# A change to a kernel

A Trainium2 kernel in raw Bass. Each change is traced through the code before it is run; then its result is given, and at the end why.

## The inputs

From the reference program:

~~~python
D_MODEL = 1024
BATCH = 1
SEQ = 512
DEPTH = 1
DEC_BATCH = 1
DEC_SEQ = 512
PAST_LEN = 128
CONV_WIDTH = D_MODEL // 2
HYENA_WIDTH = D_MODEL // 2
CONV_KERNEL = 31
SHORT_KERNEL = 3
POS_EMB_DIM = 33
POS_BANDS = (POS_EMB_DIM - 1) // 2
FILTER_FFN = 64
FAST_DECAY_PCT = 0.3
SLOW_DECAY_PCT = 1.5
DECAY_TARGET = 1e-2
N_EXPERTS = 16
EXPERT_D_FF = 1408
CAPACITY_FACTOR = 2
PROJ_COLS = 2 * CONV_WIDTH + 3 * HYENA_WIDTH + 2 * D_MODEL
NORM_EPS = 1e-6
LN_EPS = 1e-5
kernel_name = 'hybrid_conformer_hyena_ec_moe_encoder'
_drawn_inputs = setup_inputs
def setup_inputs(seed: int = 0) -> dict:
    key = jax.random.key(seed)
    ks = iter(jax.random.split(key, 40))
    D, Da, Db, E, F = D_MODEL, CONV_WIDTH, HYENA_WIDTH, N_EXPERTS, EXPERT_D_FF
    def nrm(shape, scale):
        return jax.random.normal(next(ks), shape, jnp.float32) * scale
    return {
        'x_prompt': nrm((BATCH, SEQ, D), 1.0),
        'x_sample': nrm((DEC_BATCH, DEC_SEQ, D), 1.0),
        'norm1_g': 1.0 + nrm((DEPTH, D), 0.02),
        'w_in': nrm((DEPTH, D, PROJ_COLS), D ** -0.5),
        'b_in': nrm((DEPTH, PROJ_COLS), 0.01),
        'conv_dw_w': nrm((DEPTH, CONV_KERNEL, Da), CONV_KERNEL ** -0.5),
        'conv_dw_b': nrm((DEPTH, Da), 0.01),
        'conv_ln_g': 1.0 + nrm((DEPTH, Da), 0.02),
        'conv_ln_b': nrm((DEPTH, Da), 0.01),
        'conv_w_out': nrm((DEPTH, Da, D), Da ** -0.5),
        'conv_b_out': nrm((DEPTH, D), 0.01),
        'hy_short_w': nrm((DEPTH, SHORT_KERNEL, 3 * Db), SHORT_KERNEL ** -0.5),
        'hy_short_b': nrm((DEPTH, 3 * Db), 0.01),
        'hy_f_w1': nrm((DEPTH, POS_EMB_DIM, FILTER_FFN), POS_EMB_DIM ** -0.5),
        'hy_f_b1': nrm((DEPTH, FILTER_FFN), 0.1),
        'hy_f_w2': nrm((DEPTH, FILTER_FFN, FILTER_FFN), FILTER_FFN ** -0.5),
        'hy_f_b2': nrm((DEPTH, FILTER_FFN), 0.1),
        'hy_f_w3': nrm((DEPTH, FILTER_FFN, FILTER_FFN), FILTER_FFN ** -0.5),
        'hy_f_b3': nrm((DEPTH, FILTER_FFN), 0.1),
        'hy_f_w4': nrm((DEPTH, FILTER_FFN, 2 * Db), FILTER_FFN ** -0.5),
        'hy_f_freq': 1.0 + nrm((DEPTH, FILTER_FFN), 0.05),
        'hy_skip': nrm((DEPTH, Db), 1.0),
        'hy_w_out': nrm((DEPTH, Db, D), Db ** -0.5),
        'hy_b_out': nrm((DEPTH, D), 0.01),
        'w_o': nrm((DEPTH, D, D), D ** -0.5),
        'norm2_g': 1.0 + nrm((DEPTH, D), 0.02),
        'router_w': nrm((DEPTH, D, E), D ** -0.5),
        'exp_w_gate': nrm((DEPTH, E, D, F), D ** -0.5),
        'exp_w_up': nrm((DEPTH, E, D, F), D ** -0.5),
        'exp_w_down': nrm((DEPTH, E, F, D), F ** -0.5),
        'norm_f_g': 1.0 + nrm((D,), 0.02),
    }
def setup_inputs(seed=0):
    import zlib
    import numpy as np
    out = dict(_drawn_inputs(seed))
    spreads = {}
    factors = {'norm1_g': 2.69,
     'b_in': 4.506,
     'conv_dw_b': 17.976,
     'conv_ln_g': 16.257,
     'conv_ln_b': 39.128,
     'conv_b_out': 34.919,
     'hy_short_b': 4.666,
     'hy_f_b1': 4.821,
     'hy_f_b2': 4.577,
     'hy_f_b3': 4.121,
     'hy_f_freq': 7.501,
     'hy_b_out': 33.261,
     'norm2_g': 3.578,
     'norm_f_g': 7.625}
    for name, (base, spread) in spreads.items():
        noise = np.random.default_rng([zlib.crc32(name.encode()), seed]).standard_normal(out[name].shape)
        drawn = base * np.exp(spread * noise) if base else spread * noise
        out[name] = __import__('jax').numpy.asarray(drawn.astype(out[name].dtype))
    for name, factor in factors.items():
        out[name] = (out[name] * factor).astype(out[name].dtype)
    return out
~~~

## The kernel

This version passes the check below. Parts that the changes do not touch are left out, as marked.

~~~python
from contextlib import ExitStack
import math
import concourse.bass as bass
from concourse import mybir
P = 128
F32 = mybir.dt.float32
F32R = mybir.dt.float32r
U32 = mybir.dt.uint32
ALU = mybir.AluOpType
ACT = mybir.ActivationFunctionType
AX_X = mybir.AxisListType.X
KB = 1024
# ... lines 13 to 27 left out
def hybrid_encoder_kernel(
# ... lines 29 to 39 left out
    conv_w_out: bass.AP,
    hy_w_out: bass.AP,
# ... lines 42 to 50 left out
):
    L, D = x_prompt.shape
    PROJ = w_in.shape[1]
    DC = conv_w_out.shape[0]
    E, _, F = w_gate.shape
# ... lines 56 to 59 left out
    KD, KC, LT = D // P, DC // P, L // P
# ... lines 61 to 68 left out
    with ctx:
# ... lines 70 to 74 left out
        ONES = at("ones", 2.5, [P, P])
# ... lines 76 to 102 left out
        APAD = at("a_padded", 152, [P, KC, 2, L + 2 * PAD])
        CONV = at("conv_sum", 169, [P, KC, 2, L])
        FF = at("ffn_params", 185, [FFN, ffn.shape[1]])
        ZP = at("zpos", 186, [zpos.shape[0], L])
        FARG = at("sin_argument", 188, [FFN, L])
        FK = at("sin_turns", 190, [FFN, L])
        FH = [at("filter_h1", 192, [FFN, L]), at("filter_h2", 194, [FFN, L]), at("filter_h3", 205.5, [FFN, L])]
# ... lines 110 to 134 left out
        UB = (at("hyena_out_hi", 56, [P, KC, 2, L], F32R), at("hyena_out_lo", 72, [P, KC, 2, L], F32R))
        LNSQ = at("ln_square", 185, [P, 2, L])
        LNRS = at("ln_rstd", 164, [P, 2, L])
        AT = (at("conv_out_hi", 152, [P, KC, 2, L], F32R), at("conv_out_lo", 169, [P, KC, 2, L], F32R))
        OUT_RAW = [at(f"wout_raw{j}", 120 + 2 * j, [P, KC, P]) for j in range(4)]
        OUT_SPLIT = [(at(f"wout_hi{j}", 128 + 4 * j, [P, KC, P], F32R), at(f"wout_lo{j}", 130 + 4 * j, [P, KC, P], F32R))
# ... lines 141 to 171 left out
        PS = ctx.enter_context(nc.psum_tensor("ps", [P, 8, 512], F32))
# ... lines 173 to 181 left out
        ones_set, pads_set = sem("ones_set"), sem("pads_set")
# ... lines 183 to 193 left out
        g_ready, g_stored = sem("g_ready"), sems("g_stored", 2)
        conv_done = sem("conv_done")
# ... lines 196 to 204 left out
        ln_mm, ln_used = sem("ln_mm"), sem("ln_used")
        ln_sq, ln_root, ln_x, at_hi, at_lo = (
            sem("ln_sq"), sem("ln_root"), sem("ln_x"), sem("at_hi"), sem("at_lo"))
        o_landed = sems("o_landed", 4)
        o_hi, o_lo, o_used = sem("o_hi"), sem("o_lo"), sem("o_used")
# ... lines 210 to 228 left out
        def ge(eng, s, value):
            if not isinstance(value, int) or value > 0:
                eng.wait_ge(s, value)
# ... lines 232 to 242 left out
        CONV_SEC = (2, 4, lambda i, j: 2 * i + j // 2 + (KC if j % 2 == 0 else 0))
        HYENA_SEC = (KC, 3, lambda i, j: 2 * KC + (KC, 2 * KC, 0)[j] + i)
        GATE_SEC = (4, 4, lambda i, j: 5 * KC + 4 * i + j)
        SECTIONS = [CONV_SEC, HYENA_SEC, GATE_SEC]
        UNITS = [(s, i, j) for s in range(3) for i in range(SECTIONS[s][0]) for j in range(SECTIONS[s][1])]
        def use_of(s, i, j):
            return sum(n for n, width, _ in SECTIONS[:s] if j < width) + i
        def unit_after(s, i, j):
            if i + 1 < SECTIONS[s][0]:
                return s, i + 1, j
            for t in range(s + 1, 3):
                if j < SECTIONS[t][1]:
# ... lines 255 to 263 left out
        def seq_rows(t):
            src = x_prompt if t < LT else x_sample
            return src[(t % LT) * P:(t % LT + 1) * P, :]
# ... lines 267 to 299 left out
                return 16 * (FIRST.index(n) // RAWS + 1)
            return e * (16 * (NB // RAWS)) + 16 * ((n - SKIPPED) // RAWS + 1)
        def wo_slot(n):
            return n % 4 + (4 if KD <= n < KD + 4 else 0)
        X2T_ORDER = [(h, t - h) for t in range(TT + 1) for h in range(2) if 0 <= t - h < TT]
        def x2T_count(h, t):
            return X2T_ORDER.index((h, t)) + 1
        def load_expert(sp, n, e, count):
            kind, c, k = BODY[n]
            owner = e - 1 if (kind, c) == ("down", 2) else e
            tiles, width = place_of(kind, c, k)
            src, _, _ = src_of(kind, c, k, owner)
            sp.dma_start(EW[count % RAWS][:, 0:tiles, 0:width], src).then_inc(e_landed[count % RAWS], 16)
        @block.sync
        def _(sp):
            sp.dma_start(SM[:], small).then_inc(small_in, 16)
            for t in range(TT):
                sp.dma_start(X[:, t, :], seq_rows(t)).then_inc(x_in[t], 16)
            def load_w(s, i, j):
                c = SECTIONS[s][2](i, j)
                sp.dma_start(RAW[j][:], w_in[:, c * P:(c + 1) * P].rearrange("(k p) n -> p k n", p=P)).then_inc(w_landed[j], 16)
            for j in range(4):
                load_w(0, 0, j)
                if j == 0:
                    sp.dma_start(FF[:], ffn).then_inc(ffn_in, 16)
                    sp.dma_start(ZP[:], zpos).then_inc(zpos_in, 16)
            for s, i, j in UNITS:
                if (s, i, j) == (2, 0, 0):
                    sp.wait_ge(short_done, 3 * KC)
                    sp.wait_ge(vT_mm, 2 * KC)
                    sp.wait_ge(x0_stored, 16 * KC)
                    sp.dma_start(W4[:], ffn_w4).then_inc(w4_in, 16)
                    sp.dma_start(DECAY[:], decay.rearrange("(t p) n -> p t n", p=P)).then_inc(decay_in, 16)
                after = unit_after(s, i, j)
                if after:
                    sp.wait_ge(w_lo, split_count((s, i, j)))
                    load_w(*after)
                if s == 1 and j == 2:
                    sp.wait_ge(short_done, 3 * i + 3)
                    sp.dma_start(x0_dram[i, :, :], SHORTS[0][:].rearrange("p s n -> p (s n)")).then_inc(x0_stored, 16)
                if s == 2 and i == SECTIONS[2][0] - 1 and j % 2:
                    sp.wait_ge(w_lo, len(UNITS) - 3 + j)
                    table = (cosine, sine)[j // 2]
                    sp.dma_start(TABLE_RAW[j // 2][:], table.rearrange("(t p) n -> p t n", p=P)).then_inc(table_in, 16)
                if s == 2:
                    q = 4 * i + j
                    sp.wait_ge(g_ready, q + 1)
                    sp.dma_start(gate_dram[q, :, :], GSTAGE[q % 2][:].rearrange("p s n -> p (s n)")).then_inc(g_stored[q % 2], 16)
            sp.wait_ge(cos_lo, 1)
            sp.dma_start(SKIP[:], hy_skip.to_broadcast([P, DC])).then_inc(skip_in, 16)
            for s in range(2):
                if s == 0:
                    sp.wait_ge(taps_ready, LT)
                else:
                    sp.wait_ge(ub_lo, KC)
                sp.dma_start(X0[:], x0_dram[:, :, s * L:(s + 1) * L].rearrange("k p n -> p k n")).then_inc(x0_in, 16)
# ... lines 356 to 365 stand in the diff
                    sp.wait_ge(y_lo, 4 * LT)
                    for q in range(2):
                        sp.wait_ge(g_stored[q], 16 * KD)
                if dt >= 2:
                    sp.wait_ge(m_lo, dt - 1)
                for n in (2 * dt, 2 * dt + 1):
                    sp.dma_start(GIN[n % 4][:].rearrange("p s n -> p (s n)"),
                                 gate_dram[(n % 2) * KD + dt, :, :]).then_inc(gin_in[n % 4], 16)
            def load_residual(n):
                h, t = n // TT, n % TT
                ge(sp, x2_ready, n - 3)
                sp.dma_start(XRES[n % 4][:], seq_rows(t)[:, h * 512:(h + 1) * 512]).then_inc(gin_in[n % 4], 16)
            for n in range(2 * KD):
                h, k = n // KD, n % KD
                sp.wait_ge(o_lo, 2 * KD + n - 3)
                sp.dma_start(WO_RAW[n % 4][:], w_o[k * P:(k + 1) * P, h * 512:(h + 1) * 512]).then_inc(o_landed[n % 4], 16)
                if n == 3:
                    sp.wait_ge(o_used, 2 * KD)
                    sp.wait_ge(m_lo, KD)
                    sp.dma_start(NG2[:], norm2_g.to_broadcast([P, D])).then_inc(ng2_in, 16)
                    for r in range(4):
                        load_residual(r)
            for count in range(EARLY):
                load_expert(sp, FIRST[count], 0, count)
            for n in range(4, 2 * TT):
                load_residual(n)
            for count, n in enumerate(FIRST):
                if count < EARLY:
                    continue
                if count == EARLY:
                    sp.wait_ge(x2_mm, 2 * TT)
                elif count >= RAWS:
                    sp.wait_ge(e_lo, count - RAWS + 1)
                load_expert(sp, n, 0, count)
                if count == RAWS - 1:
                    sp.wait_ge(logits_mm, TT)
                    sp.dma_start(NGF[:], norm_f_g.to_broadcast([P, D])).then_inc(ngf_in, 16)
            with sp.Fori(1, E) as e:
                for n in range(NB):
                    sp.wait_ge(e_lo, e * NB + (n - SKIPPED - RAWS + 1))
                    load_expert(sp, n, e, n - SKIPPED + NB)
            for n in range(LEAD, LEAD + SKIPPED):
                count = NB * E - SKIPPED + n - LEAD
                sp.wait_ge(e_lo, count - RAWS + 1)
                load_expert(sp, n, E, count)
            sp.wait_ge(added, 16 * E)
            for t in range(TT):
                sp.dma_start(XF[t][:], acc_dram[t * P:(t + 1) * P, :]).then_inc(x_in[t], 16)
            for t in range(TT):
                sp.wait_ge(fin_out, t + 1)
                dst = (y_prompt if t < LT else y_sample)[(t % LT) * P:(t % LT + 1) * P, :]
                sp.dma_start(dst, XO[t % 2][:]).then_inc(fin_stored[t % 2], 16)
            for i in range(2):
                sp.wait_ge(fin_stored[i], 16 * TT // 2)
        @block.gpsimd
        def _(pool):
            nc.gpsimd.memset(ONES[:], 1.0 / DC).then_inc(ones_set, 1)
            nc.gpsimd.memset(EPS[:, 0:1], 1e-6).then_inc(ones_set, 1)
            nc.gpsimd.memset(EPS[:, 1:2], 1e-5).then_inc(ones_set, 1)
            nc.gpsimd.memset(AFFW[:], 0.0).then_inc(ones_set, 1)
# ... lines 426 to 431 left out
            for lt in range(LT):
                h = HF[lt % 2]
                pool.wait_ge(taps_ready, lt + 1)
                ge(pool, eo_lo, lt)
                nc.gpsimd.tensor_tensor(HSUM[:, 0:DC], h[:, 0:DC], h[:, DC:2 * DC], ALU.add).then_inc(eo_sum, 1)
                nc.gpsimd.tensor_tensor(HSUM[:, DC:2 * DC], h[:, DC:2 * DC], h[:, 0:DC], ALU.subtract).then_inc(eo_sum, 1)
            for s in range(2):
                for f in range(LT):
# ... lines 440 to 443 left out
                    if s == 0:
                        pool.wait_ge(ln_root, 2)
                        pool.wait_ge(ln_sq, f + 1)
                        nc.gpsimd.tensor_tensor(CONV[:, f, :, :], CONV[:, f, :, :], LNRS[:], ALU.mult).then_inc(ln_x, 1)
                    else:
                        pool.wait_ge(at_hi, f + 1)
                        nc.gpsimd.tensor_tensor(AT[1][:, f, :, :], CONV[:, f, :, :], AT[0][:, f, :, :].bitcast(F32),
# ... lines 451 to 495 left out
        def _(act):
            steps = Steps(act, a_step)
            def high(out, src, s, **scale):
                nc.scalar.activation(out, src, ACT.Copy, **scale).then_inc(s, 1)
# ... lines 500 to 502 left out
            def hT_high(g):
                s, k = g // KD, g % KD
                act.wait_ge(xT_ready, g + 1)
                high(HT[0][:, k, s * L:(s + 1) * L], PS[:, g % 4, :], hT_hi, scale=col("norm1", k))
# ... lines 507 to 518 left out
            def split_w(s, i, j):
# ... lines 520 to 523 left out
                high(SPLIT[j][0][:], RAW[j][:], w_hi)
# ... lines 525 to 534 left out
            for s, i, j in UNITS:
                c = SECTIONS[s][2](i, j)
                z = PS[:, 2 * j:2 * j + 2, :]
                if s == 0 and j % 2 == 0:
                    ct = 2 * i + j // 2
                    act.wait_ge(w_used, used_count((s, i, j)))
                    ge(act, a_ready, ct - 1)
                    nc.scalar.activation(SIG[ct % 2][:], z, ACT.Sigmoid, bias=col("b_in", c)).then_inc(z_free, 1)
                if s == 1:
                    act.wait_ge(w_used, used_count((s, i, j)))
                    act.wait_ge(pads_set, 4)
                    ge(act, short_done, 3 * (i - 1) + j + 1)
                    nc.scalar.activation(ZPAD[j][:, :, 1:L + 1], z, ACT.Identity, bias=col("b_in", c)).then_inc(z_free, 1)
                    act.wait_ge(z_free, KC + 3 * i + j + 1)
                    if j == 0:
                        ge(act, x0_stored, 16 * i)
                        act.wait_ge(a_ready, KC)
                    if j == 1:
                        ge(act, vT_mm, 2 * i)
                    if j == 2:
                        act.wait_ge(v_ready, i + 1)
                    cc = c - 2 * KC
                    nc.scalar.activation(SHORTS[j % 2][:], ZPAD[j][:, :, 1:L + 1], ACT.Identity, bias=col("short_b", cc),
                                         scale=col("short_w", cc * SHORT + 1)).then_inc(short_mid, 1)
                if s == 2:
                    q = 4 * i + j
                    act.wait_ge(w_used, used_count((s, i, j)))
                    ge(act, g_stored[q % 2], 16 * (q // 2))
                    if q == 0:
                        act.wait_ge(short_done, 3 * KC)
                    nc.scalar.activation(GSTAGE[q % 2][:], z, ACT.Sigmoid, bias=col("b_in", c)).then_inc(g_ready, 1)
                after = unit_after(s, i, j)
                if after:
                    split_w(*after)
                if s == 0 and i == 0 and j < 2:
                    mlp_sine(j + 1)
                if s == 1 and j == 2:
                    for q in range(2):
                        act.wait_ge(vT_mm, 2 * i + q + 1)
                        high(VT[0][:, q * LT:(q + 1) * LT, i * P:(i + 1) * P],
                             PS[:, 6 + q, :].rearrange("p (t n) -> p t n", n=P), vT_hi)
            act.wait_ge(w_used, len(UNITS))
            for n, table in enumerate((COS, SIN)):
                act.wait_ge(table_in, 32)
                high(table[0][:], TABLE_RAW[n][:], table_hi)
            for lt in range(LT):
                act.wait_ge(taps_ready, lt + 1)
                ge(act, norm_mm, lt)
                nc.scalar.activation(HABS[:], HF[lt % 2][:], ACT.Abs).then_inc(abs_ready, 1)
                act.wait_ge(eo_sum, 2 * lt + 2)
                high(EO[0][:, lt, :, :], HSUM[:].rearrange("p (s n) -> p s n", s=2), eo_hi)
            act.wait_ge(norm_mm, LT)
            act.wait_ge(cos_lo, 1)
            nc.scalar.activation(NROW[:], PS[0:1, 6, :], ACT.Copy).then_inc(norm_row, 1)
            act.wait_ge(g_stored[0], 16 * KD)
            act.wait_ge(g_stored[1], 16 * KD)
            for ct in range(KC):
                act.wait_ge(ln_x, ct + 1)
                ge(act, ln_used, ct)
                nc.scalar.activation(LNSQ[:], CONV[:, ct, :, :], ACT.Square).then_inc(ln_sq, 1)
            act.wait_ge(ln_mm, 2)
            act.wait_ge(ones_set, 4)
            nc.scalar.activation(LNRS[:], PS[:, 2:4, :], ACT.Sqrt, bias=EPS[:, 1:2]).then_inc(ln_root, 1)
            def spectrum_high(s, f):
                for part, y in enumerate((YRE, YIM)):
                    act.wait_ge(y_val, 2 * (s * LT + f) + part + 1)
                    if s:
                        act.wait_ge(y_mm, f + 1)
                    high(y[0][:, f, :], YV[part][:], y_hi)
            def hyena_high(s):
# ... lines 605 to 610 stand in the diff
                    if s == 0:
                        act.wait_ge(ln_x, KC + f + 1)
                        steps.then(nc.scalar.activation(CONV[:, f, :, :], CONV[:, f, :, :], ACT.Silu,
                                                        bias=col("ln_b", f), scale=col("ln_g", f)))
# ... lines 615 to 626 stand in the diff
                    act.wait_ge(o_used, 2 * KD + n - 3)
                elif n == 2 * KD - 1:
                    act.wait_ge(x2_mm, TT)
# ... lines 630 to 637 stand in the diff
                for n in (2 * dt + 4, 2 * dt + 5):
                    if n < 2 * KD:
                        split_out(n)
                    else:
                        split_wo(n - 2 * KD)
            def square_rows(h, t):
                n = h * TT + t
                act.wait_ge(x2_ready, n + 1)
                ge(act, x2_sq, n)
                nc.scalar.activation(JUNK2[0][:], X2[:, t, h * 512:(h + 1) * 512], ACT.Square,
                                     accum_out=SUMSQ2[:, t, h:h + 1]).then_inc(x2_sq, 1)
            def x2T_copy(h, t):
                act.wait_ge(x2T_mm, x2T_count(h, t))
                ge(act, logits_mm, t - 1)
                nc.scalar.activation(X2T[t % 2][:, 4 * h:4 * h + 4, :].rearrange("p k n -> p (k n)"),
                                     PS[:, 4 + 2 * (t % 2) + h, :], ACT.Copy).then_inc(x2T_ready, 1)
            for n in range(4, 2 * KD):
                split_wo(n)
            for t in range(TT):
                square_rows(0, t)
            for t in range(TT + 1):
                if t < TT:
                    x2T_copy(0, t)
                if t:
                    x2T_copy(1, t - 1)
                    square_rows(1, t - 1)
                    act.wait_ge(var_ready, TT + t)
                    nc.scalar.activation(RSTD2[:, t - 1:t], RSTD2[:, t - 1:t], ACT.Sqrt, bias=EPS[:, 0:1]).then_inc(roots, 1)
            act.wait_ge(exp_in, 1)
            nc.scalar.activation(AFF[:], AFF[:], ACT.Exp).then_inc(exp_out, 1)
            act.wait_ge(affT_mm, 1)
            nc.scalar.activation(ROWS[0][:], PS[0:48, 3, :], ACT.Copy).then_inc(rows_ready, 1)
            def split_e(n, e, base):
                r, (tiles, width) = slot_of(n, e), place_of(*BODY[n][:2], 0)
                act.wait_ge(e_landed[r], landed_of(n, e))
                ge(act, e_used, base + pos(n, e) - SPLITS + 1)
                q = pos_mod(n, e, SPLITS)
                high(ES[q][0][:, 0:tiles, 0:width], EW[r][:, 0:tiles, 0:width], e_hi)
            def silu(c, e, base):
                last_gate = pos(BODY.index(("gate", c, 1)), e)
                act.wait_ge(e_used, base + last_gate + 1)
                ge(act, hid_ready, NF * e + c)
                w = FC[c][1]
                nc.scalar.activation(SG[:, 0:w], PS[:, 0, 0:w], ACT.Silu).then_inc(silu_ready, 1)
            def hidT_high(c, e, base):
                act.wait_ge(hidT_mm, NF * e + c + 1)
                tiles = FC[c][1] // P
                high(HIDT[0][:, 0:tiles, :].rearrange("p t n -> p (t n)"), PS[:, 6, 0:tiles * P], hidT_hi)
            def xsT_high(e):
                act.wait_ge(xsT_mm, e + 1)
                high(XST[0][:].rearrange("p k n -> p (k n)"), PS[:, 6:8, :].rearrange("p a n -> p (a n)"), xsT_hi)
            def gate_out(e, used):
                for dh in range(2):
                    act.wait_ge(slots_ready, 2)
                    act.wait_ge(e_used, used + dh)
                    ge(act, added, e * 16)
# ... lines 694 to 721 left out
            for q in range(SKIPPED):
# ... lines 723 to 726 left out
                high(ES[count % SPLITS][0][:, 0:tiles, :], EW[count % RAWS][:, 0:tiles, :], e_hi)
# ... lines 728 to 740 left out
        def _(dve):
            steps = Steps(dve, v_step)
            V = nc.vector
            def low(out, src, high_part, s):
                V.tensor_tensor(out, src, high_part.bitcast(F32), ALU.subtract).then_inc(s, 1)
# ... lines 746 to 765 left out
            def split_w(s, i, j):
                dve.wait_ge(w_hi, split_count((s, i, j)))
                low(SPLIT[j][1][:], RAW[j][:], SPLIT[j][0][:], w_lo)
            def conv_taps(ct, taps):
                for tap in taps:
                    src = APAD[:, ct, :, tap:tap + L]
                    w = col("dw_w", ct * TAPS + tap)
                    if tap == 0:
                        ins = V.tensor_scalar(CONV[:, ct, :, :], src, w, col("dw_b", ct), ALU.mult, ALU.add)
                    else:
                        ins = V.scalar_tensor_tensor(CONV[:, ct, :, :], src, w, CONV[:, ct, :, :], ALU.mult, ALU.add)
                    if tap == TAPS - 1:
                        ins.then_inc(conv_done, 1)
# ... lines 779 to 797 left out
            for s, i, j in UNITS:
                c = SECTIONS[s][2](i, j)
                if s == 0 and j % 2 == 1:
                    ct = 2 * i + j // 2
                    dve.wait_ge(w_used, used_count((s, i, j)))
                    dve.wait_ge(z_free, ct + 1)
                    dve.wait_ge(pads_set, 1)
                    V.scalar_tensor_tensor(APAD[:, ct, :, PAD:PAD + L], PS[:, 2 * j:2 * j + 2, :], col("b_in", c),
                                           SIG[ct % 2][:], ALU.add, ALU.mult).then_inc(a_ready, 1)
# ... lines 807 to 822 left out
                if s == 1 and j == 2:
                    for q in range(2):
                        dve.wait_ge(vT_hi, 2 * i + q + 1)
                        low(VT[1][:, q * LT:(q + 1) * LT, i * P:(i + 1) * P],
# ... lines 827 to 834 left out
            low(COS[1][:], TABLE_RAW[0][:], COS[0][:], cos_lo)
            dve.wait_ge(decay_in, 16)
            def eo_low(lt):
                dve.wait_ge(eo_hi, lt + 1)
                low(EO[1][:, lt, :, :], HSUM[:].rearrange("p (s n) -> p s n", s=2), EO[0][:, lt, :, :], eo_lo)
            for lt in range(LT):
                dve.wait_ge(taps_mm, lt + 1)
                ge(dve, abs_ready, lt - 1)
                ge(dve, eo_sum, 2 * (lt - 1))
                for q in range(2):
                    out = V.tensor_tensor(HF[lt % 2][:, q * DC:(q + 1) * DC], PS[:, 4 + q, :], DECAY[:, lt, :], ALU.mult)
                out.then_inc(taps_ready, 1)
                if lt:
                    eo_low(lt - 1)
            eo_low(LT - 1)
            dve.wait_ge(norm_mm, LT)
            dve.wait_ge(norm_row, 1)
            dve.wait_ge(skip_in, 16)
            V.scalar_tensor_tensor(SKIPN[:], PS[:, 6, :], float(DC), SKIP[:], ALU.mult, ALU.mult).then_inc(skip_norm, 1)
            dve.wait_ge(ln_mm, 1)
            for ct in range(KC):
                V.tensor_tensor(CONV[:, ct, :, :], CONV[:, ct, :, :], PS[:, 0:2, :], ALU.subtract).then_inc(ln_x, 1)
            dve.wait_ge(norm_col, 1)
            steps.then(V.reciprocal(NORMC[:], PS[:, 7, 0:KC]))
            V.tensor_scalar(NORMC[:], NORMC[:], 1.0 / DC / DC, None, ALU.mult).then_inc(norm_col, 1)
            dve.wait_ge(norm_col, 2)
            def spectrum(f):
                re, im = (PS[:, 4, :], PS[:, 5, :]) if f % 2 == 0 else (PS[:, 6, :], PS[:, 7, :])
                cos_h, sin_h = col("cos_half", f), col("sin_half", f)
                dve.wait_ge(k_mm, f + 1)
                dve.wait_ge(skip_norm, 1)
                steps.did(V.scalar_tensor_tensor(KTMP[0][:], im, sin_h, SKIPN[:], ALU.mult, ALU.subtract))
                steps.then(V.tensor_scalar(KTMP[1][:], re, sin_h, None, ALU.mult))
                V.scalar_tensor_tensor(KR[:, f, :], re, cos_h, KTMP[0][:], ALU.mult, ALU.subtract).then_inc(k_ready, 1)
                V.scalar_tensor_tensor(KI[:, f, :], im, cos_h, KTMP[1][:], ALU.mult, ALU.add).then_inc(k_ready, 1)
                dve.wait_ge(k_ready, 2 * f + 2)
            spectrum(0)
            spectrum(1)
            dve.wait_ge(ln_root, 1)
            V.reciprocal(LNRS[:], LNRS[:]).then_inc(ln_root, 1)
            spectrum(2)
            spectrum(3)
            def products(s, f):
                n = s * LT + f
                uc, us = PS[:, 2 * (f % 2), :], PS[:, 2 * (f % 2) + 1, :]
                dve.wait_ge(u_mm, n + 1)
                for tmp, (u, k) in zip(YT, ((uc, KR), (us, KI), (us, KR), (uc, KI))):
                    out = V.tensor_tensor(tmp[:], u, k[:, f, :], ALU.mult)
                out.then_inc(u_used, 1)
                dve.wait_ge(u_used, n + 1)
                for part, op in enumerate((ALU.add, ALU.subtract)):
                    ge(dve, y_lo, 2 * n - 1 + part)
                    V.tensor_tensor(YV[part][:], YT[2 * part][:], YT[2 * part + 1][:], op).then_inc(y_val, 1)
                dve.wait_ge(y_val, 2 * n + 2)
            def hyena_out(s):
                dve.wait_ge(x0_in, 16 * (s + 1))
                dve.wait_ge(y_mm, LT * (s + 1))
                for ct in range(KC):
                    V.scalar_tensor_tensor(X0[:, ct, :], PS[:, 4 + ct, :], NORMC[:, ct:ct + 1], X0[:, ct, :],
                                           ALU.mult, ALU.mult).then_inc(uy_ready, 1)
# ... lines 895 to 900 stand in the diff
            products(1, 0)
            products(1, 1)
# ... lines 903 to 919 stand in the diff
                    j = n % 4
                    dve.wait_ge(o_used, n + 1)
                    dve.wait_ge(gin_in[j], 16 * (n // 4 + 1))
                    V.scalar_tensor_tensor(GIN[j][:], PS[:, 2 * j:2 * j + 2, :], col(("conv_b", "hy_b")[q], dt), GIN[j][:],
                                           ALU.add, ALU.mult).then_inc(m_free, 1)
                j = 2 * dt % 4
                dve.wait_ge(m_free, 2 * dt + 2)
                V.tensor_tensor(GIN[j][:], GIN[j][:], GIN[j + 1][:], ALU.add).then_inc(m_val, 1)
                for n in (2 * dt + 4, 2 * dt + 5):
                    if n < 2 * KD:
                        split_out(n)
                dve.wait_ge(m_hi, dt + 1)
                low(MT[1][:, dt, :, :], GIN[j][:], MT[0][:, dt, :, :], m_lo)
                for n in (2 * dt + 4 - 2 * KD, 2 * dt + 5 - 2 * KD):
                    if n >= 0:
                        split_wo(n)
            def add_residual(h, t):
                n = h * TT + t
                dve.wait_ge(x2_mm, n + 1)
                dve.wait_ge(gin_in[n % 4], 16 * (KD // 2 + n // 4 + 1))
                V.tensor_tensor(X2[:, t, h * 512:(h + 1) * 512], PS[:, t if h == 0 else t % 2, :], XRES[n % 4][:],
                                ALU.add).then_inc(x2_ready, 1)
            V.tensor_tensor(ROUTER, ROUTER, col("norm2", 0, KD)[:, :, None].to_broadcast([P, KD, E]),
                            ALU.mult).then_inc(router_ready, 1)
            for n in range(4, 2 * KD - 1):
                split_wo(n)
            add_residual(0, 0)
            split_wo(2 * KD - 1)
            for t in range(1, TT):
                add_residual(0, t)
            dve.wait_ge(ng2_in, 16)
            def row_scale(t):
                dve.wait_ge(x2_sq, TT + t + 1)
                V.tensor_scalar(RSTD2[:, t:t + 1], SUMSQ2[:, t, 0:1], SUMSQ2[:, t, 1:2], 1.0 / D,
                                ALU.add, ALU.mult).then_inc(var_ready, 1)
                dve.wait_ge(roots, TT + t + 1)
                steps.then(V.reciprocal(RSTD2[:, t:t + 1], RSTD2[:, t:t + 1]))
            def norm_rows(t):
                ge(dve, tok_stored[t % 2], 16 * (t // 2))
                V.scalar_tensor_tensor(TOK[t % 2][:], X2[:, t, :], RSTD2[:, t:t + 1], NG2[:], ALU.mult, ALU.mult).then_inc(tok_ready, 1)
            for t in range(TT + 1):
                if t < TT:
                    add_residual(1, t)
                if t:
                    row_scale(t - 1)
                if 1 <= t < TT:
                    norm_rows(t - 1)
            logits = PS[:, 2, 0:TT * E].rearrange("p (t e) -> p t e", e=E)
            dve.wait_ge(logits_mm, TT)
            steps.then(V.tensor_tensor(AFF[:], logits, RSTD2[:, :, None].to_broadcast([P, TT, E]), ALU.mult))
            steps.then(V.reduce_max(RMAX[:], AFF[:], AX_X))
            V.tensor_tensor(AFF[:], AFF[:], RMAX[:, :, None].to_broadcast([P, TT, E]), ALU.subtract).then_inc(exp_in, 1)
            dve.wait_ge(exp_out, 1)
            steps.then(V.reduce_sum(RSUM[:], AFF[:], AX_X))
            steps.then(V.reciprocal(RSUM[:], RSUM[:]))
            for q in range(2):
# ... lines 976 to 997 left out
            def split_e(n, e, base):
# ... lines 999 to 1001 left out
                low(ES[q][1][:, 0:tiles, 0:width], EW[r][:, 0:tiles, 0:width], ES[q][0][:, 0:tiles, 0:width], e_lo)
            def hidden(c, e, base):
# ... lines 1004 to 1006 left out
                ge(dve, hidT_mm, NF * e + c)
                w = FC[c][1]
                V.tensor_tensor(HID[:, 0:w], SG[:, 0:w], PS[:, 1, 0:w], ALU.mult).then_inc(hid_ready, 1)
            def hidT_low(c, e):
                dve.wait_ge(hidT_hi, NF * e + c + 1)
                tiles = FC[c][1] // P
                low(HIDT[1][:, 0:tiles, :].rearrange("p t n -> p (t n)"), PS[:, 6, 0:tiles * P],
                    HIDT[0][:, 0:tiles, :].rearrange("p t n -> p (t n)"), hidT_lo)
            def xsT_low(e):
                dve.wait_ge(xsT_hi, e + 1)
                low(XST[1][:].rearrange("p k n -> p (k n)"), PS[:, 6:8, :].rearrange("p a n -> p (a n)"),
# ... lines 1018 to 1040 left out
            for q in range(SKIPPED):
# ... lines 1042 to 1044 left out
                low(ES[count % SPLITS][1][:, 0:tiles, :], EW[count % RAWS][:, 0:tiles, :],
# ... lines 1046 to 1058 left out
                    final_rows(t - 1)
            final_rows(TT - 1)
        @block.tensor
        def _(pe):
            def product(out, a, b, first, last):
                nc.tensor.matmul(out, a[0], b[0], start=first, stop=False)
                nc.tensor.matmul(out, a[0], b[1], start=False, stop=False)
                return nc.tensor.matmul(out, a[1], b[0], start=False, stop=last)
            pe.wait_ge(small_in, 16)
            for g in range(2 * KD):
                s, k = g // KD, g % KD
                pe.wait_ge(scaled, (s + 1) * LT)
                ge(pe, hT_lo, g - 3)
                for t in range(LT):
                    mm = nc.tensor.transpose(PS[:, g % 4, t * P:(t + 1) * P], X[:, s * LT + t, k * P:(k + 1) * P], IDENT)
                mm.then_inc(xT_ready, 1)
            pe.wait_ge(hT_lo, 2 * KD)
            def filter_layer(layer):
                pe.wait_ge(ffn_in, 16)
                pe.wait_ge(zpos_in, 16)
                ge(pe, mlp_sin, layer)
                rows = zpos.shape[0] if layer == 0 else FFN
                src = ZP[:] if layer == 0 else FH[layer - 1][:]
                nc.tensor.matmul(PS[0:FFN, 6, :], FF[0:rows, layer * FFN:(layer + 1) * FFN], src,
                                 start=True, stop=True).then_inc(mlp_mm, 1)
            filter_layer(0)
            for s, i, j in UNITS:
                pe.wait_ge(w_lo, split_count((s, i, j)))
                before = unit_before((s, i, j))
                if before:
                    bs, bi, bj = before
                    if bs == 0 and bj % 2 == 0:
                        pe.wait_ge(z_free, 2 * bi + bj // 2 + 1)
                    elif bs == 0:
                        pe.wait_ge(a_ready, 2 * bi + bj // 2 + 1)
                    elif bs == 1:
                        pe.wait_ge(z_free, KC + 3 * bi + bj + 1)
                    else:
                        pe.wait_ge(g_ready, 4 * bi + bj + 1)
                if s == 2 and i == 0 and j == 3:
                    pe.wait_ge(vT_lo, 2 * KC)
                if (s, i, j) == (0, 0, 3):
                    pe.wait_ge(mlp_arg, 3)
                for k in range(KD):
                    for q in range(2):
                        mm = product(PS[:, 2 * j + q, :], (SPLIT[j][0][:, k, :], SPLIT[j][1][:, k, :]),
                                     (HT[0][:, k, q * L:(q + 1) * L], HT[1][:, k, q * L:(q + 1) * L]), k == 0, k == KD - 1)
                mm.then_inc(w_used, 1)
                if s == 0 and i == 0 and j < 2:
                    filter_layer(j + 1)
                if s == 1 and j == 2:
                    pe.wait_ge(v_ready, i + 1)
                    if i == 0:
                        pe.wait_ge(a_ready, KC)
                    for q in range(2):
                        ge(pe, vT_lo, 2 * (i - 1) + q + 1)
# ... lines 1115 to 1123 stand in the diff
                    mm = nc.tensor.matmul(PS[:, 4 + q, :], FH[2][:, lt * P:(lt + 1) * P], W4[:, q * DC:(q + 1) * DC],
                                          start=True, stop=True)
                mm.then_inc(taps_mm, 1)
            def norm(lt):
                pe.wait_ge(abs_ready, lt + 1)
                for q in range(2):
                    mm = nc.tensor.matmul(PS[:, 6, :], ONES[:], HABS[:, q * DC:(q + 1) * DC],
                                          start=lt == 0 and q == 0, stop=lt == LT - 1 and q == 1)
                mm.then_inc(norm_mm, 1)
            for lt in range(LT):
                taps(lt)
# ... lines 1135 to 1145 stand in the diff
            mm.then_inc(norm_col, 1)
            def table_tile(table, n, f):
                return table[0][:, n, f * P:(f + 1) * P], table[1][:, n, f * P:(f + 1) * P]
            def spectrum(f):
                if f == 0:
                    pe.wait_ge(cos_lo, 1)
                    pe.wait_ge(sin_lo, 1)
                    pe.wait_ge(eo_lo, LT)
                elif f == 1:
                    pe.wait_ge(skip_norm, 1)
                    pe.wait_ge(norm_col, 2)
                else:
                    pe.wait_ge(k_ready, 2 * (f - 1))
                for q, table in enumerate((COS, SIN)):
                    bank = 4 + 2 * (f % 2) + q
                    for n in range(LT):
                        mm = product(PS[:, bank, :], table_tile(table, n, f), (EO[0][:, n, q, :], EO[1][:, n, q, :]),
                                     n == 0, n == LT - 1)
                mm.then_inc(k_mm, 1)
            spectrum(0)
            spectrum(1)
            for ct in range(KC):
                pe.wait_ge(ln_sq, ct + 1)
                for q in range(2):
                    mm = nc.tensor.matmul(PS[:, 2 + q, :], ONES[:], LNSQ[:, q, :], start=ct == 0, stop=ct == KC - 1)
                if ct < KC - 1:
                    mm.then_inc(ln_used, 1)
            mm.then_inc(ln_mm, 1)
            spectrum(2)
            spectrum(3)
            def transform(s, f):
                n = s * LT + f
                if n < 2:
                    pe.wait_ge(ln_root, 1)
                    pe.wait_ge(ln_x, KC)
                else:
                    pe.wait_ge(u_used, n - 1)
                for q, table in enumerate((COS, SIN)):
                    for m in range(LT):
                        mm = product(PS[:, 2 * (f % 2) + q, :], table_tile(table, m, f),
                                     (VT[0][:, s * LT + m, :], VT[1][:, s * LT + m, :]), m == 0, m == LT - 1)
                mm.then_inc(u_mm, 1)
            def back(s, f):
                if f == 0:
                    ge(pe, uy_ready, s * KC)
                    pe.wait_ge(k_ready, 2 * LT)
                for q, (y, table) in enumerate(((YRE, COS), (YIM, SIN))):
                    pe.wait_ge(y_lo, 2 * (s * LT + f) + q + 1)
                    for ct in range(KC):
                        part = slice(ct * P, (ct + 1) * P)
                        mm = product(PS[:, 4 + ct, :], (y[0][:, f, part], y[1][:, f, part]),
                                     (table[0][:, f, :], table[1][:, f, :]), f == 0 and q == 0, f == LT - 1 and q == 1)
                mm.then_inc(y_mm, 1)
            pe.wait_ge(vT_lo, 2 * KC)
            for f in range(LT):
                transform(0, f)
# ... lines 1202 to 1213 left out
            for n in range(2 * KD):
                j = n % 4
                pe.wait_ge(o_lo, n + 1)
                if n == 2:
                    pe.wait_ge(uy_ready, 2 * KC)
                ge(pe, m_free, n - 3)
                src = (AT, UB)[n % 2]
                if n == 1:
                    pe.wait_ge(ub_lo, 2 * KC)
                for k in range(KC):
                    for q in range(2):
                        mm = product(PS[:, 2 * j + q, :], (OUT_SPLIT[j][0][:, k, :], OUT_SPLIT[j][1][:, k, :]),
                                     (src[0][:, k, q, :], src[1][:, k, q, :]), k == 0, k == KC - 1)
                mm.then_inc(o_used, 1)
# ... lines 1228 to 1230 left out
            for k in range(KD):
                pe.wait_ge(o_lo, 2 * KD + k + 1)
                pe.wait_ge(m_lo, k + 1)
                for t in range(TT):
# ... lines 1235 to 1240 left out
                    elif t == TT - 1:
                        mm.then_inc(o_used, 1)
# ... lines 1243 to 1250 left out
            def second_half(t):
                pe.wait_ge(x2_ready, t + 1 if t < 2 else TT + t - 1)
                for k in range(KD):
                    if t == 0:
                        pe.wait_ge(o_lo, 3 * KD + k + 1)
# ... lines 1256 to 1293 left out
            def gate_up(c, e, base):
                for n, (kind, cc, kh) in enumerate(BODY):
# ... lines 1296 to 1301 left out
                    if kh == 0 and kind == "gate":
                        ge(pe, hid_ready, NF * e + c)
# ... lines 1304 to 1308 left out
            def down(c, e, counts):
                tiles = FC[c][1] // P
                pe.wait_ge(hidT_lo, NF * e + c + 1)
                if c == 0:
                    ge(pe, ye_ready, e)
# ... lines 1314 to 1347 left out
def kernel(**inputs):
# ... lines 1349 to 1355 left out
    L, D = xp.shape
    DC = w("conv_w_out").shape[0]
# ... lines 1358 to 1388 left out
    arrays = {
        "x_prompt": xp, "x_sample": xs, "small": small, "ffn": ffn, "ffn_w4": w("hy_f_w4"), "zpos": zpos, "decay": decay,
        "cosine": np.cos(angle).astype(f32), "sine": np.sin(angle).astype(f32),
        "w_in": w("w_in"), "conv_w_out": w("conv_w_out"), "hy_w_out": w("hy_w_out"), "w_o": w("w_o"),
# ... lines 1393 to 1403 left out
~~~

## The check

Each version is built for the chip and then run in the instruction-level simulator with its race detector on. The run must end, and the outputs must be finite and agree with the reference within bounds. A version can fail by a data race, a semaphore race, a deadlock, NaN or inf, wrong values, a read of memory that it has not written, or a refusal by the build. The simulator fills memory that was never written with NaN and refuses most reads of bytes that still belong to an earlier tile.

## Change 1, to the kernel above

~~~diff
--- before.py
+++ after.py
@@ -356,10 +356,10 @@
             sp.wait_ge(k_ready, LT)
             sp.wait_ge(u_mm, 2 * LT)
             for dt in range(KD):
-                for n in (2 * dt, 2 * dt + 1):
+                for n in ((0, 1, 2, 3) if dt == 0 else () if dt == 1 else (2 * dt, 2 * dt + 1)):
                     if n >= 4:
                         sp.wait_ge(o_lo, n - 3)
-                    src = (conv_w_out, hy_w_out)[n % 2][:, dt * P:(dt + 1) * P]
+                    src = (conv_w_out, hy_w_out)[n % 2][:, n // 2 * P:(n // 2 + 1) * P]
                     sp.dma_start(OUT_RAW[n % 4][:], src.rearrange("(k p) n -> p k n", p=P)).then_inc(o_landed[n % 4], 16)
                 if dt == 0:
                     sp.wait_ge(ub_lo, 2 * KC)
@@ -605,6 +605,11 @@
                 for ct in range(KC):
                     act.wait_ge(uy_ready, s * KC + ct + 1)
                     high(UB[0][:, ct, s, :], X0[:, ct, :], ub_hi)
+            def split_out(n):
+                j = n % 4
+                act.wait_ge(o_landed[j], 16 * (n // 4 + 1))
+                ge(act, o_used, n - 3)
+                high(OUT_SPLIT[j][0][:], OUT_RAW[j][:], o_hi)
             for s in range(2):
                 for f in range(LT):
                     spectrum_high(s, f)
@@ -615,12 +620,9 @@
                         high(AT[0][:, f, :, :], CONV[:, f, :, :], at_hi)
                     if (s, f) == (1, 1):
                         hyena_high(0)
+            for n in range(4):
+                split_out(n)
             hyena_high(1)
-            def split_out(n):
-                j = n % 4
-                act.wait_ge(o_landed[j], 16 * (n // 4 + 1))
-                ge(act, o_used, n - 3)
-                high(OUT_SPLIT[j][0][:], OUT_RAW[j][:], o_hi)
             def split_wo(n):
                 act.wait_ge(o_landed[n % 4], 16 * (KD // 2 + n // 4 + 1))
                 if n < KD:
@@ -630,8 +632,6 @@
                 else:
                     act.wait_ge(o_used, 2 * KD + max(n - KD + 1, 0) if n >= KD + 4 else 2 * KD)
                 high(WO_SPLIT[wo_slot(n)][0][:], WO_RAW[n % 4][:], o_hi)
-            for n in range(4):
-                split_out(n)
             for dt in range(KD):
                 act.wait_ge(m_val, dt + 1)
                 high(MT[0][:, dt, :, :], GIN[2 * dt % 4][:], m_hi)
@@ -895,6 +895,10 @@
                 for ct in range(KC):
                     dve.wait_ge(ub_hi, s * KC + ct + 1)
                     low(UB[1][:, ct, s, :], X0[:, ct, :], UB[0][:, ct, s, :], ub_lo)
+            def split_out(n):
+                j = n % 4
+                dve.wait_ge(o_hi, n + 1)
+                low(OUT_SPLIT[j][1][:], OUT_RAW[j][:], OUT_SPLIT[j][0][:], o_lo)
             dve.wait_ge(ln_mm, 2)
             for f in range(LT):
                 products(0, f)
@@ -903,17 +907,13 @@
             hyena_out(0)
             products(1, 2)
             products(1, 3)
+            for n in range(4):
+                split_out(n)
             hyena_out(1)
-            def split_out(n):
-                j = n % 4
-                dve.wait_ge(o_hi, n + 1)
-                low(OUT_SPLIT[j][1][:], OUT_RAW[j][:], OUT_SPLIT[j][0][:], o_lo)
             def split_wo(n):
                 dve.wait_ge(o_hi, 2 * KD + n + 1)
                 slot = WO_SPLIT[wo_slot(n)]
                 low(slot[1][:], WO_RAW[n % 4][:], slot[0][:], o_lo)
-            for n in range(4):
-                split_out(n)
             for dt in range(KD):
                 for q in range(2):
                     n = 2 * dt + q
@@ -1115,9 +1115,15 @@
                         for t in range(LT):
                             mm = nc.tensor.transpose(PS[:, 6 + q, t * P:(t + 1) * P], SHORTS[1][:, q, t * P:(t + 1) * P], IDENT)
                         mm.then_inc(vT_mm, 1)
+            pe.wait_ge(conv_done, KC)
+            pe.wait_ge(ones_set, 4)
+            pe.wait_ge(g_ready, 4 * SECTIONS[2][0] - 3)
+            for ct in range(KC):
+                for q in range(2):
+                    mm = nc.tensor.matmul(PS[:, q, :], ONES[:], CONV[:, ct, q, :], start=ct == 0, stop=ct == KC - 1)
+            mm.then_inc(ln_mm, 1)
             pe.wait_ge(g_ready, 4 * SECTIONS[2][0])
             pe.wait_ge(w4_in, 16)
-            pe.wait_ge(ones_set, 4)
             def taps(lt):
                 ge(pe, taps_ready, lt)
                 for q in range(2):
@@ -1135,11 +1141,6 @@
                 if lt:
                     norm(lt - 1)
             norm(LT - 1)
-            pe.wait_ge(conv_done, KC)
-            for ct in range(KC):
-                for q in range(2):
-                    mm = nc.tensor.matmul(PS[:, q, :], ONES[:], CONV[:, ct, q, :], start=ct == 0, stop=ct == KC - 1)
-            mm.then_inc(ln_mm, 1)
             pe.wait_ge(norm_row, 1)
             for ct in range(KC):
                 mm = nc.tensor.matmul(PS[:, 7, ct:ct + 1], NROW[:, ct * P:(ct + 1) * P], IDENT[0:1, 0:1], start=True, stop=True)
~~~

### Trace

1. Hunks in order.
 - SP: at dt=0 loads OUT_RAW[0..3], at dt=1 none; source column becomes n // 2. Touches `o_landed`.
 - ACT: `split_out` defined earlier; its four calls move ahead of `hyena_high(1)`. Touches OUT_SPLIT hi, `o_hi`.
 - DVE: the same move ahead of `hyena_out(1)`. Touches OUT_SPLIT lo, `o_lo`.
 - PE: the mean matmuls over CONV (banks 0 and 1, `ln_mm`) move ahead of the taps, with waits on `conv_done`, `ones_set` and `g_ready` 13; the old block goes.

2. SP indices. At dt=0, n=0,1,2,3 takes columns n // 2 = 0,0,1,1, alternating conv and hyena weights. At dt=2, n=4,5 gives 2; at dt=7, n=14,15 gives 7. All 16 loads occur once. Load 4 still waits `o_lo` 1, so slot 0 has been read by ACT and DVE. Each `o_landed[j]` gets 16 from load j, and `act.wait_ge(o_landed[j], 16 * (n // 4 + 1))` asks 16 for n<4. Load j+4 follows the consumer, so one semaphore never covers two loads in flight. The index change closes.

3. Are bytes 120–128 KB (OUT_RAW) and 128–144 KB (OUT_SPLIT) free earlier? Loads 2 and 3 formerly came after `ub_lo` 8, the splits after `uy_ready` 5 or more. Now both rest on `sp.wait_ge(k_ready, LT)` and `sp.wait_ge(u_mm, 2 * LT)`, carried to ACT by `o_landed` and to DVE by `o_hi`. The declarations of VT, COS, YV and YRE are left out. What is printed: VT is two parts of 8*512*4 = 16 KiB, and `u_mm` 8 is the end of its last reader, `transform(1, 3)`. Loads 0 and 1 already took 120–124 under that wait in the passing version. A 32 KiB VT filling 120–152, just below APAD, fits, but is not shown. No printed tile other than OUT_RAW and OUT_SPLIT occupies 120–144. This remains the open risk; no conflict is shown.

4. Could the four splits deadlock? ACT reaches them after `spectrum_high(1, 3)`, needing `y_val` 16 from `products(1, 3)` and `y_mm` 4. DVE reaches its part after `products(1, 3)`. The loads need `u_mm` 8; `transform(1, 3)` needs `u_used` 6, from `products(1, 1)`. SP's earlier wait `ub_lo` 4 comes from `hyena_out(0)`, which both engines serve before this point (`hyena_high(0)` sits at (1, 1)). Neither split waits on `uy_ready`, and `o_used` is skipped for n<4. No cycle is found in the printed lines.

5. `o_lo` 1 no longer implies that `hyena_out(1)` ran. Does a PE output matmul overwrite banks still being read? n=0 writes banks 0 and 1, last read by `products(1, 2)`; DVE posts `o_lo` after `dve.wait_ge(u_used, n + 1)` of (1, 3). n=1 writes 2 and 3, whose reads that same wait covers, and UB is guarded by `ub_lo` 8. n=2 writes 4 and 5, read by `hyena_out(1)`: `pe.wait_ge(uy_ready, 2 * KC)` closes it, and n=3 is behind that wait.

6. n=0 also reads AT[1], written by GpSimd with `at_lo`. Formerly `o_lo` followed `y_mm` 8, hence the `y_lo` counts; that never covered the AT[1] write placed after them for f=3. So the passing code must get this order from elsewhere, in the omitted lines 1202–1213. The move does not remove a covering edge.

7. Mean matmuls, banks 0 and 1. The last user is unit (2, 3, 0), j=0, q=12. Its ACT read posts `g_ready` 13, and 4*4-3 = 13: exact. Units q=13..15 use banks 2–7, so ACT's remaining reads do not share a bank. Later writers of banks 0 and 1 are `transform`, behind `pe.wait_ge(ln_x, KC)`. Taps, norm and spectrum use 4–7; `ln_sq` products use 2 and 3. The result survives until DVE subtracts it.

8. Is CONV final, and can `conv_done` 4 arrive while PE withholds taps? `conv_taps` calls lie in omitted parts of the DVE stream, but everything from `low(COS[1][:]...` through the taps loop is printed and has none. So all convolution precedes `dve.wait_ge(taps_mm, lt + 1)`. ACT's table copies need `w_used` 24 or so (8+12+16=36 units), all posted by PE earlier. No cycle appears. CONV is next changed behind `dve.wait_ge(ln_mm, 1)`.

9. `ones_set` 4 still precedes `norm`, and covers ONES now. `ln_mm` is raised by PE only, 1 then 2; both DVE and ACT see the same counts. DVE still waits `norm_mm` and `norm_row` before its `ln_mm` wait, so LNSQ's overwrite of FF and ZP comes no earlier relative to the taps. The F32 matmul operands are the same as before.

10. The riskiest access is ACT's write of OUT_SPLIT before the inverse transform ends; `sp.wait_ge(u_mm, 2 * LT)` orders it after VT's last read, with the layout inferred. PSUM is closed by `uy_ready` 8 and `g_ready` 13. The forecast is a pass, with a data race in that region as the remainder.

Verdict before the run: it passes the check (chance of passing: 86 in 100).

### Result

The version passed the check.

## Why change 1 passed

A near version deadlocked:

~~~text
DeadlockException: Deadlock detected!
simulate(): machine quiescent with 49 timeline(s) still parked — deadlock:
  core 0 I-1307: parked on SemWait { wait: SyncWait { sync_type: semaphore, id: 185, ant_name: Some("o_landed2"), wait_mode: sem_ge_imm, wait_value: Some(16), wait_reg: None }, receive_overhead_ns: 8 }
  core 0 I-2520: parked on SemWait { wait: SyncWait { sync_type: semaphore, id: 187, ant_name: Some("o_hi"), wait_mode: sem_ge_imm, wait_value: Some(3), wait_reg: None }, receive_overhead_ns: 7 }
[cut]
~~~

From that version to this one:

~~~diff
--- before.py
+++ after.py
@@ -357,8 +357,8 @@
             sp.wait_ge(u_mm, 2 * LT)
             for dt in range(KD):
-                for n in (2 * dt, 2 * dt + 1):
+                for n in ((0, 1, 2, 3) if dt == 0 else () if dt == 1 else (2 * dt, 2 * dt + 1)):
                     if n >= 4:
                         sp.wait_ge(o_lo, n - 3)
-                    src = (conv_w_out, hy_w_out)[n % 2][:, dt * P:(dt + 1) * P]
+                    src = (conv_w_out, hy_w_out)[n % 2][:, n // 2 * P:(n // 2 + 1) * P]
                     sp.dma_start(OUT_RAW[n % 4][:], src.rearrange("(k p) n -> p k n", p=P)).then_inc(o_landed[n % 4], 16)
                 if dt == 0:
~~~

The risky place is the four early splits. ACT and DVE now run `split_out(0)` to `split_out(3)` before `hyena_high(1)` and `hyena_out(1)`, while SP stands at `sp.wait_ge(ub_lo, 2 * KC)`, that is 8. The last four of those increments come from `hyena_out(1)`. Any load the four splits need must therefore be issued before that wait. `for n in ((0, 1, 2, 3) if dt == 0 else () if dt == 1 else (2 * dt, 2 * dt + 1)):` does this: the last waits ahead of all four loads are `k_ready` 4 and `u_mm` 8 (SP's earlier `ub_lo` 4 is fed by `hyena_out(0)`, which also precedes the splits), and `u_mm` 8 needs `u_used` 6 from `products(1, 1)`, which precedes the splits.

In the near version the loop was `(2 * dt, 2 * dt + 1)`, so loads 2 and 3 stood behind the `ub_lo` wait. Its message shows waits for `o_landed2` at 16 (likely ACT's `split_out(2)`) and for `o_hi` at 3 (likely DVE's). DVE could not reach `hyena_out(1)`, and SP likely stood at `ub_lo`, though its line is in the cut part. The rule comes from the code: each engine's stream waits in order, so the loads must precede a wait fed by their own consumers.

`n // 2` keeps each weight column right now that `dt` is 0 for all four loads.

On a chip. No chip run of this version is shown, and a pass in the simulator leaves that open.

The trace in hindsight. The forecast was right. Step 4 decided it, with step 3's finding that loads 2 and 3 left the `ub_lo` 8 wait: the loads need `u_mm` 8, which needs no split. Step 4 did not state that the old place would have closed a cycle.
False in step 8: "`w_used` 24 or so"; the wait is `len(UNITS)`, 8+12+16 = 36.
Loose, not false, in step 3: the splits formerly "after `uy_ready` 5 or more"; `hyena_high(1)` ends on a wait for 8.
Steps 3 and 6 rested partly on left-out lines (the layout of VT and other tiles, the guard of AT[1]); the simulator pass settles these doubts for the simulator only.

To carry over. When a consumer is moved ahead of work that some wait counts, check that the loads feeding it are issued before that wait in the loading engine's stream; where loads are regrouped, recheck every index derived from the loop variable.
